# A change to a kernel

A Trainium2 kernel in raw Bass. Each change is traced through the code before it is run; then its result is given, and at the end why.

## The inputs

From the reference program:

~~~python
D_MODEL = 1024
BATCH = 1
SEQ = 256
DEPTH = 1
HEAD_DIM = 64
HEADS_DIFF = 4
HEADS_MOBA = 8
N_HEADS_TOTAL = HEADS_DIFF + HEADS_MOBA
DIFF_WIDTH = HEADS_DIFF * 2 * HEAD_DIM
MOBA_WIDTH = HEADS_MOBA * HEAD_DIM
MIX_WIDTH = DIFF_WIDTH + MOBA_WIDTH
IN_PROJ_WIDTH = 3 * MIX_WIDTH
DIFF_Q_BLOCK = 128
MOBA_BLOCK = 256
MOBA_TOPK = 3
MOBA_Q_CHUNK = 16
NUM_BUCKETS = 32
MAX_DISTANCE = 2048
N_GROUPS = 4
EXPERTS_PER_GROUP = 8
N_EXPERTS = N_GROUPS * EXPERTS_PER_GROUP
EXPERTS_PER_TOKEN = 2
EXPERT_HIDDEN = 256
DISPATCH_CHUNK = 256
RMS_EPS = 1e-6
NEG_INF = -1e30
DEPTH_2 = 2
N_A = DEPTH_2 // 2
N_B = DEPTH_2 - N_A
EXPAND = 2
D_INNER = EXPAND * D_MODEL
SSM_HEAD_DIM = 64
SSM_HEADS = D_INNER // SSM_HEAD_DIM
HEADS_PER_GROUP = SSM_HEADS // N_GROUPS
D_STATE = 128
CONV_K = 4
CONV_DIM = D_INNER + 2 * N_GROUPS * D_STATE
IN_PROJ_DIM = 2 * D_INNER + 2 * N_GROUPS * D_STATE + SSM_HEADS
CHUNK = 128
DT_MIN = 0.001
DT_MAX = 0.1
SB_HEAD_DIM = 64
SB_BLOCK = 128
def setup_inputs(seed=0):
    out = dict(first_inputs(seed))
    for name, value in second_inputs(seed + 1).items():
        if name != "x":
            out[name + "_2"] = value
    return out
def setup_inputs(seed=0):
    import zlib
    import numpy as np
    out = dict(_drawn_inputs(seed))
    spreads = {}
    factors = {'lambda_q1': 8.0,
     'moba_q_g': 3.306,
     'moba_k_g': 3.092,
     'm_conv_b_2': 6.623,
     'm_D_2': 2.779,
     'kv_norm_2': 4.254,
     'k_norm_2': 8.0,
     's_norm_2': 4.474,
     'q_norm_2': 8.0,
     'ple_norm_2': 6.426}
    for name, (base, spread) in spreads.items():
        noise = np.random.default_rng([zlib.crc32(name.encode()), seed]).standard_normal(out[name].shape)
        drawn = base * np.exp(spread * noise) if base else spread * noise
        out[name] = __import__('jax').numpy.asarray(drawn.astype(out[name].dtype))
    for name, factor in factors.items():
        out[name] = (out[name] * factor).astype(out[name].dtype)
    return out
~~~

## The kernel

This version passes the check below. Parts that the changes do not touch are left out, as marked.

~~~python
import math
from contextlib import ExitStack
import numpy as np
import concourse.bass as bass
from concourse import mybir
F32 = mybir.dt.float32
R32 = mybir.dt.float32r
I32 = mybir.dt.int32
ALU = mybir.AluOpType
ACT = mybir.ActivationFunctionType
AX = mybir.AxisListType
P = 128
D = 1024
S = 256
TT = S // P
KT = D // P
HD = 64
DIFF_HEADS, MOBA_HEADS = 4, 8
UNITS = DIFF_HEADS + MOBA_HEADS
MAPS = 2 * DIFF_HEADS + MOBA_HEADS
BUCKETS, MAX_DISTANCE = 32, 2048
EXPERTS, GROUPS, PER_GROUP, HIDDEN = 32, 4, 8, 256
SLOTS = 32
QUAD = 4
QUADS = EXPERTS // QUAD
D_INNER, SSM_HEADS, CONV_K = 2048, 32, 4
CONV_TILES = 24
SB_HEADS = 16
# ... lines 29 to 31 left out
RING = 12
UNIT = 2048
UNITS_A = 16
# ... lines 35 to 37 left out
HT_HI_SLOT = 3
ARENA = 19776
# ... lines 40 to 65 left out
    at, col = {}, 0
    for name in CONSTS:
        at[name] = (col, parts[name].shape[1])
        col += parts[name].shape[1]
    return np.concatenate([np.asarray(parts[n], np.float32) for n in CONSTS], 1), at
def two_blocks(nc, d, out):
# ... lines 72 to 74 left out
    with ctx:
# ... lines 76 to 79 left out
        base = -(-nc.sbuf_base // 64) * 64
# ... lines 81 to 84 left out
        ring, ring_r = twin("ring", [P, RING, UNIT], 0)
        arena, arena_r = twin("arena", [P, ARENA], RING * UNIT)
        hT, hT_lo = twin("hT", [P, KT, S], RING * UNIT + ARENA)
        hT_hi = ring_r[:, HT_HI_SLOT, :].rearrange("p (a b) -> p a b", a=KT)
# ... lines 89 to 95 left out
        ga = sb("ga", [P, KT])
        headp = sb("headp", [P, 3, SSM_HEADS])
# ... lines 98 to 100 left out
        pbuf = sb("pbuf", [P, TT, 256])
        counts_i = sb("counts_i", [P, 2], I32)
        banks = [ctx.enter_context(nc.psum_tensor(f"bank{i}", [P, 512], F32)) for i in range(8)]
# ... lines 104 to 123 left out
        def over(ap, *dims):
            n = ap.shape[1]
            return ap.unsqueeze(2).to_broadcast([P, n, dims[0]])
        def repeat(ap, n):
            return ap.unsqueeze(1).to_broadcast([P, n, ap.shape[1]])
        def cols(ap, n):
            return ap.rearrange("p (a b) -> p a b", a=n)
# ... lines 131 to 133 left out
        A = Arena()
# ... lines 135 to 147 left out
        u_sb, tab, onehot = A(384), A(UNITS), A(384)
# ... lines 149 to 184 left out
        E_.at = 16896
# ... lines 186 to 188 left out
        K = Arena()
# ... lines 190 to 194 left out
        hT2, hT2_lo = K.twin(KT, S)
# ... lines 196 to 202 left out
        bias_dram = nc.dram_tensor("bias_rows", (UNITS, 384), F32, kind="Internal").ap()
        hi_a, lo_a, hi_w, lo_w, hi_turned, lo_turned, turned2, hi_turned2, lo_turned2, yT_hi_ready, yT_lo_ready, tap_ready = map(
            sem, ("hi_a", "lo_a", "hi_w", "lo_w", "hi_turned", "lo_turned", "turned2", "hi_turned2", "lo_turned2",
                  "yT_hi_ready", "yT_lo_ready", "tap_ready"))
        x_loaded, const_loaded, rows_loaded, small_loaded, lam_loaded = map(sem, (
            "x_loaded", "const_loaded", "rows_loaded", "small_loaded", "lam_loaded"))
        tab_loaded, ones_set, u_ps, u_ready, u_stored, hank_loaded = map(sem, (
            "tab_loaded", "ones_set", "u_ps", "u_ready", "u_stored", "hank_loaded"))
        full_a = [sem(f"full_a{i}") for i in range(RING)]
# ... lines 212 to 214 left out
        gains_ps, gains_ready, lam_sum, lam_exp = map(sem, (
            "gains_ps", "gains_ready", "lam_sum", "lam_exp"))
        ss_ready, hn_ready, turn_ps, turned, x_ready = map(sem, (
            "ss_ready", "hn_ready", "turn_ps", "turned", "x_ready"))
        proj_act, proj_dve, qkT_ps, qkT_ready = map(sem, ("proj_act", "proj_dve", "qkT_ps", "qkT_ready"))
        logits_ps, nmax_ready, probs_ready, w_ready, wT_ps, wT_ready, pv_ps, sqd_ready, y_ready = map(
# ... lines 221 to 240 left out
        ssy_ready, yn_ready, yT_ps, yT_ready, xd_ready = map(sem, (
            "ssy_ready", "yn_ready", "yT_ps", "yT_ready", "xd_ready"))
        p_loaded, pT_ps, pT_ready, sig_ready = map(sem, ("p_loaded", "pT_ps", "pT_ready", "sig_ready"))
        projb_act, projb_dve, qkTb_ps, qkTb_ready = map(sem, (
            "projb_act", "projb_dve", "qkTb_ps", "qkTb_ready"))
        zz_ps, ln_ready, sp_ready, suf_ps, we_ready, wm_ready, ob_ps, o_ready = map(sem, (
# ... lines 247 to 254 left out
        units_a = [wide(w_in, c, h) for c in range(6) for h in range(2)]
# ... lines 256 to 267 left out
        AT_KV = len(units_b)
        units_b += [wide(d["w_kv_2"], c, h) for c in range(4) for h in range(2)]
        units_b += [wide(d["s_in_2"][0], c, h) for c in range(4) for h in range(2)]
        AT_SOUT = len(units_b)
# ... lines 272 to 283 left out
        def a_slot(n):
            return 4 + (n % SHORT - UNITS_A % SHORT) % SHORT
# ... lines 286 to 289 left out
        SPLIT = [n for n in range(UNITS_B) if n not in (AT_PLE0 + 1, AT_PLE1 + 1)]
        H_KV, H_MOUT = SPLIT.index(AT_KV), SPLIT.index(AT_MOUT)
        H_PLE0, H_SOUT, H_PLE1 = SPLIT.index(AT_PLE0), SPLIT.index(AT_SOUT), SPLIT.index(AT_PLE1)
        class WeightsA:
            split, slot, used, hi_ready, lo_ready = range(UNITS_A), a_slot, used_a, hi_a, lo_a
            def full(n):
                return full_a[a_slot(n)], 16 * (n // SHORT + 1)
        class WeightsB:
            split, slot, used, hi_ready, lo_ready, full = SPLIT, b_slot, used_b, hi_w, lo_w, b_full
# ... lines 299 to 306 left out
        SPLIT_TURNS = [0, 1, 3, 4, 5, 6, 7]
# ... lines 308 to 310 left out
        block = ctx.enter_context(nc.Block())
        @block.sync
        def _(sp):
# ... lines 314 to 319 stand in the diff
                at = GAIN[name]
# ... lines 321 to 327 stand in the diff
                    for i, m in enumerate(("lambda_q1", "lambda_k1", "lambda_q2", "lambda_k2")):
# ... lines 329 to 334 stand in the diff
                      .then_inc(small_loaded, 16)
                    sp.dma_start(wr[:, :, 0:GROUPS], d["router_group"][0].rearrange("(p k) n -> p k n", k=KT))\
                      .then_inc(small_loaded, 16)
                    for g in range(GROUPS):
                        sp.dma_start(wr[:, :, GROUPS + PER_GROUP * g:GROUPS + PER_GROUP * (g + 1)],
                                     d["router_expert"][0, g].rearrange("(p k) n -> p k n", k=KT))\
# ... lines 341 to 343 left out
                if n == 8:
                    sp.wait_ge(u_ready, 1)
                    sp.dma_start(bias_dram, u_sb[0:UNITS, :]).then_inc(u_stored, 16)
                if n == 10:
                    sp.wait_ge(u_stored, 16)
                    sp.dma_start(hank, bass.AP(bias_dram.tensor, 0, [[1, P], [384, UNITS], [1, 256]]))\
                      .then_inc(hank_loaded, 16)
                if n >= SHORT:
                    sp.wait_ge(used_a, n - SHORT + 1)
                sp.dma_start(cols(ring[:, a_slot(n), :], 4), units_a[n]).then_inc(full_a[a_slot(n)], 16)
            for j, (v, e) in enumerate(QUAD_UNITS):
                sp.wait_ge(used_a, UNITS_A - SHORT + j + 1 if j < SHORT else min(UNITS_A, UNITS_A - 4 + j - SHORT + 1))
                sp.dma_start(ring[:, e_slot(j), :], v[e]).then_inc(full_a[e_slot(j)], 16)
            sp.wait_ge(npass_ready, 1)
# ... lines 358 to 360 left out
            with sp.Fori(1, npass * QUADS) as q:
                for j, (v, e) in enumerate(QUAD_UNITS):
                    sp.wait_ge(used_e, q * RING + (j + 1 - RING))
                    src = v[bass.ds((q % QUADS) * QUAD + e, 1)].rearrange("e p n -> (e p) n")
                    sp.dma_start(ring[:, e_slot(j), :], src).then_inc(full_a[e_slot(j)], 16)
            for n in range(UNITS_B):
                if n < SHORT:
                    sp.wait_ge(used_e, first_free + n)
                else:
                    sp.wait_ge(used_b, n - SHORT + 1)
                dst = cols(ring[:, b_slot(n), :], 2 if n in (AT_PLE0 + 1, AT_PLE1 + 1) else 4)
                sp.dma_start(dst, units_b[n]).then_inc(full_b[n % SHORT], 16)
            sp.wait_ge(x_ready, 24)
            sp.dma_start(out[0].rearrange("(t p) n -> p t n", p=P), x[:, :, :]).then_inc(out_stored, 16)
            sp.wait_ge(out_stored, 16)
        @block.scalar
        def _(act):
            chain = [0]
            def link(ins):
                chain[0] += 1
                ins.then_inc(act_step, 1)
                act.wait_ge(act_step, chain[0])
# ... lines 383 to 390 left out
            def squares(i, halves=(0, 1)):
                for half in halves:
                    for t in range(TT):
                        if i == 0:
                            act.wait_ge(x_loaded, 16 * TT)
                        else:
                            act.wait_ge(x_ready, 4 * i - 4 + 2 * half + t + 1)
                        at = (slice(None), t, slice(512 * half, 512 * half + 512))
                        act.activation(hn[at], x[at], ACT.Square, accum_out=ss[:, i, half, t:t + 1])\
                           .then_inc(ss_ready, 1)
            def hi(*hs, of=WeightsB):
                for h in hs:
                    act.wait_ge(*of.full(of.split[h]))
                    if h >= 4:
                        act.wait_ge(of.used, of.split[h - 4] + 1)
                    act.activation(w_hi(h), ring[:, of.slot(of.split[h]), :], ACT.Copy).then_inc(of.hi_ready, 1)
            def turned_hi(i, halves=(0, 1)):
                for n in range(2 * halves[0], 2 * halves[-1] + 2):
                    half, t = n // 2, n % 2
# ... lines 410 to 417 stand in the diff
            act.activation(lame[:, :], lame[:, :], ACT.Exp).then_inc(lam_exp, 1)
            hi(2, 3, of=WeightsA)
            def project(kinds, used, at, c_act, c_dve, t_ps, t_ready, sq, v, gate, turned_to, i, h0=0,
                        of=WeightsB):
                j = 0
                n_v = n_g = 0
                act.wait_ge(rs_ready, i + 1)
                pend = None
                def copy_turned(jj, dst, gain):
                    for t in range(TT):
                        act.wait_ge(t_ps, 2 * jj + t + 1)
                        src, to = cols(banks[4 + t][:, :], 4), dst[:, :, P * t:P * t + P]
                        if gain is None:
                            act.activation(to, src, ACT.Copy).then_inc(t_ready, 1)
                        else:
                            act.activation(to, src, ACT.Identity, scale=gain).then_inc(t_ready, 1)
                for c, kind in enumerate(kinds):
                    hi(h0 + 2 * c + 4, of=of)
                    act.wait_ge(used, at + 2 * c + 2)
                    for t in range(TT):
                        bank = banks[2 * (c % 2) + t]
                        if kind == "qk":
                            if j >= 1 and t == 0:
                                act.wait_ge(c_dve, 2 * j)
                            act.activation(sq[:, t, :], bank[:, :], ACT.Square, scale=rs[:, i, t:t + 1])\
                               .then_inc(c_act, 1)
                        elif kind == "v":
                            act.activation(v[:, t, 512 * n_v:512 * n_v + 512], bank[:, :], ACT.Identity,
                                           scale=rs[:, i, t:t + 1]).then_inc(c_act, 1)
                        else:
                            act.activation(gate[:, t, 512 * n_g:512 * n_g + 512], bank[:, :], ACT.Silu,
                                           scale=rs[:, i, t:t + 1])\
                               .then_inc(c_act, 1)
                    n_v += kind == "v"
                    n_g += kind == "gate"
                    hi(h0 + 2 * c + 5, of=of)
                    if pend is not None:
                        copy_turned(*pend)
                        pend = None
                    if kind == "qk":
                        pend = (j, *turned_to[j])
                        j += 1
                if pend is not None:
                    copy_turned(*pend)
            act.wait_ge(gains_ready, 3)
# ... lines 463 to 500 left out
            with act.Fori(0, npass) as r:
                for n in range(4):
# ... lines 503 to 505 left out
                    t, half = n // 2, n % 2
                    act.activation(selwT[:, 4 * half:4 * half + 4, P * t:P * t + P],
                                   cols(banks[6 + n % 2][:, :], 4), ACT.Copy).then_inc(selT_ready, 1)
                with act.Fori(0, QUADS) as g:
# ... lines 510 to 516 left out
                            act.activation(sg[:, e - 1, :], banks[4 + (e - 1) % 2][:, 0:64], ACT.Silu)\
                               .then_inc(silu_ready, 1)
                    act.wait_ge(fold_ps, q * QUAD + 2 * QUAD)
                    act.activation(sg[:, 3, :], banks[5][:, 0:64], ACT.Silu).then_inc(silu_ready, 1)
# ... lines 521 to 530 stand in the diff
            act.wait_ge(dtw_ready, 1)
            act.activation(dtl, dtw, ACT.Ln).then_inc(dtl_ready, 1)
            def xc_silu(ci):
# ... lines 534 to 601 left out
            def embed(i):
                act.wait_ge(pT_ps, i + 1)
                act.activation(pT, cols(banks[6][:, :], 2), ACT.Copy).then_inc(pT_ready, 1)
            def sigmoids(i, at, c):
                act.wait_ge(rs_ready, 4 + 2 * i)
                act.wait_ge(used_b, at + 3 + 2 * c)
                for t in range(TT):
                    if c == 1:
# ... lines 610 to 620 stand in the diff
            hi(H_PLE0 + 1, H_PLE0 + 2)
            squares(3, (1,))
            turned_hi(4, (1,))
# ... lines 624 to 631 stand in the diff
            hi(H_KV + 3)
            for n in range(4):
                half, t = n // 2, n % 2
                at = (slice(None), slice(4 * half, 4 * half + 4), slice(P * t, P * t + P))
                act.wait_ge(turned2, n + 1)
                act.activation(hT2_hi[at], hT2[at], ACT.Copy).then_inc(hi_turned2, 1)
            project(["qk", "qk", "v", "v", "qk", "qk", "gate", "gate"], used_b, AT_KV, projb_act, projb_dve,
# ... lines 639 to 645 left out
            for h in range(SB_HEADS):
                act.wait_ge(zz_ps, h + 1)
                link(act.activation(absz[:, h % 2, :], banks[h % 4][:, 0:384], ACT.Abs))
                if h >= 2:
                    act.wait_ge(sp_ready, h - 1)
                link(act.activation(expz[:, h % 2, :], absz[:, h % 2, :], ACT.Exp, scale=-1.0))
# ... lines 652 to 660 stand in the diff
            hi(H_PLE1 + 1)
            turned_hi(7, (0,))
            hi(H_PLE1 + 2)
            squares(5, (1,))
            turned_hi(7, (1,))
            hi(H_PLE1 + 3)
# ... lines 667 to 669 left out
        def _(pool):
# ... lines 671 to 677 left out
            def link(ins):
                chain[0] += 1
                ins.then_inc(pool_step, 1)
                pool.wait_ge(pool_step, chain[0])
            def rsqrt(dst, src, eps, ready, step, done):
                pool.wait_ge(ready, step)
                link(pool.tensor_scalar(dst, src, eps, None, ALU.add))
                pool.tensor_tensor(dst, dst, C("neghalf")[:, 0:src.shape[1]], ALU.pow).then_inc(done, 1)
# ... lines 686 to 691 left out
            def project(i, hs, hr, hsum, hroot):
                for j in range(4):
                    for t in range(TT):
                        v = hr[:, t, :]
                        pool.wait_ge(hsum, 2 * j + t + 1)
                        link(pool.tensor_scalar(v, hs[:, t, :], EPS * HD, None, ALU.add))
                        link(pool.tensor_tensor(v, v, C("neghalf"), ALU.pow))
                        pool.tensor_scalar(v, v, rs[:, i, t:t + 1], None, ALU.mult).then_inc(hroot, 1)
# ... lines 700 to 706 left out
            for k in range(8):
                c, g = k // 4, k % 4
                y = ym[:, c, 512 * g:512 * g + 512]
                pool.wait_ge(xt_ready, k + 1)
                if k == 0:
# ... lines 712 to 719 stand in the diff
                        pool.wait_ge(intra_ps, k)
                    pool.tensor_tensor(cols(xdte, 8), cols(xdt[:, k % 2, :], 8),
                                       over(toend[:, 8 * g:8 * g + 8], HD), ALU.mult).then_inc(xdte_ready, 1)
                for b in range(2):
# ... lines 724 to 729 stand in the diff
                y_z(j)
            rsqrt(rsy[:, 0:4], ssy[:, 0:4], EPS * 512, ssy_ready, 5, rsy_ready)
            rsqrt(rsy[:, 4:8], ssy[:, 4:8], EPS * 512, ssy_ready, 8, rsy_ready)
            norm(3)
            norm(4)
            project(4, hss_b, hrs_b, hssb_ready, hrsb_ready)
            norm(5)
        @block.vector
        def _(dve):
            chain = [0]
            def link(ins):
                chain[0] += 1
                ins.then_inc(dve_step, 1)
                dve.wait_ge(dve_step, chain[0])
            dve.memset(tab[BUCKETS:BUCKETS + 1, :], 1.0).then_inc(ones_set, 1)
            for i, (dst, n) in enumerate(((gcol, 95), (ccol, 96))):
                dve.wait_ge(gains_ps, i + 1)
                dve.tensor_copy(dst[:, 0:n], banks[4 + i][:, 0:n]).then_inc(gains_ready, 1)
            def norm(i, permuted=False):
                for t in range(TT):
                    dve.wait_ge(rs_ready, i + 1)
                    src, dst = x[:, t, :], hn[:, t, :]
                    if permuted:
                        src, dst = src.rearrange("p (j k) -> p k j", k=KT), cols(dst, KT)
                    dve.tensor_scalar(dst, src, rs[:, i, t:t + 1], None, ALU.mult)\
                       .then_inc(hn_ready, 1)
            def lo(*hs, of=WeightsB):
                for h in hs:
                    slot = of.slot(of.split[h])
# ... lines 759 to 784 stand in the diff
            lo(0, of=WeightsA)
            turn(0, G("norm1"), split=True)
            lo(1, of=WeightsA)
# ... lines 788 to 792 left out
            dve.tensor_scalar(ga[:, 0:4], G("sub", 1).to_broadcast([P, 4]), 1.0 - LAMBDA_INIT, None, ALU.mult)\
               .then_inc(gains_ready, 1)
            dve.wait_ge(gains_ready, 3)
# ... lines 796 to 804 left out
            dve.wait_ge(u_ps, 1)
            dve.tensor_copy(u_sb[0:UNITS, :], banks[7][0:UNITS, 0:384]).then_inc(u_ready, 1)
            lo(2, 3, of=WeightsA)
            def project(kinds, c_act, c_dve, t_ps, sq, qk, hs, hr, hsum, hroot, h0=0, of=WeightsB):
                j = 0
                for c, kind in enumerate(kinds):
                    lo(*([h0 + 2 * c + 3] if c else []), h0 + 2 * c + 4, of=of)
                    if kind != "qk":
                        continue
                    if j >= 2:
                        dve.wait_ge(t_ps, 2 * (j - 1))
                    for t in range(TT):
                        dve.wait_ge(c_act, 2 * c + t + 1)
                        dve.tensor_reduce(hs[:, t, :], cols(sq[:, t, :], 8), AX.X, ALU.add).then_inc(hsum, 1)
                    for t in range(TT):
                        dve.wait_ge(hroot, 2 * j + t + 1)
                        dve.tensor_tensor(cols(qk[:, j % 2, t, :], 8), cols(banks[2 * (c % 2) + t][:, :], 8),
                                          over(hr[:, t, :], HD), ALU.mult).then_inc(c_dve, 1)
                    j += 1
                lo(h0 + 2 * len(kinds) + 3, of=of)
            project(["qk", "qk", "v", "qk", "qk", "v"], proj_act, proj_dve, qkT_ps,
                    sq_a, qk_a, hss, hrs, hss_ready, hrs_ready, of=WeightsA)
# ... lines 827 to 855 left out
            def outputs(u):
# ... lines 857 to 862 left out
                else:
# ... lines 864 to 866 left out
                    for t in range(TT):
                        ins = dve.tensor_scalar(y_a[:, t, 512 + HD * h:512 + HD * h + HD],
                                                bank[:, 128 * t:128 * t + HD], prec[:, m, t:t + 1], None, ALU.mult)
                ins.then_inc(y_ready, 1)
            maxima(0)
            for u in range(UNITS + 2):
                if u + 1 < UNITS:
                    maxima(u + 1)
                if u < UNITS:
# ... lines 876 to 882 stand in the diff
                    xv = x[:, t, 512 * c:512 * c + 512]
                    dve.tensor_tensor(xv, banks[bank0 + t][:, :], xv, ALU.add).then_inc(x_ready, 1)
            for c in range(2):
                add_product(c, 2 * c, used_a, 12 + 2 * c + 2)
            dve.wait_ge(x_ready, 4)
            norm(1, permuted=True)
            turn(2, g2)
# ... lines 890 to 895 left out
            dve.tensor_tensor(gex, gl, over(gmx, 4), ALU.subtract).then_inc(gsub_ready, 1)
# ... lines 897 to 913 left out
            dve.tensor_tensor(m2, m2, m1, ALU.subtract).then_inc(edif_ready, 1)
# ... lines 915 to 941 left out
            with dve.Fori(0, npass) as r:
# ... lines 943 to 950 left out
                for t in range(TT):
                    dve.tensor_tensor(cols(selw[:, t, :], EXPERTS), cols(sel[:, t, :], EXPERTS),
                                      over(wsel[:, t, :], SLOTS), ALU.mult).then_inc(sel_ready, 1)
                with dve.Fori(0, QUADS) as g:
                    q = r * QUADS + g
                    for b in range(2):
                        dve.wait_ge(gather_ps, q * 2 + (b + 1))
                        dve.tensor_tensor(xg[:, 4 * b:4 * b + 4, :], cols(banks[4 + b][:, :], 4),
                                          over(g2[:, 4 * b:4 * b + 4], P), ALU.mult).then_inc(xg_ready, 1)
# ... lines 960 to 970 left out
            for half in range(2):
                for t in range(TT):
                    dve.tensor_copy(x[:, t, 512 * half:512 * half + 512], banks[2 * t + half][:, :])\
                       .then_inc(x_ready, 1)
            dve.wait_ge(x_ready, 8)
            def turned_y(j):
                c, g = TAIL_ORDER[j] // 4, TAIL_ORDER[j] % 4
                dve.wait_ge(yT_ps, j + 1)
                dve.tensor_tensor(yT[:, 4 * g:4 * g + 4, P * c:P * c + P], cols(banks[6 + j % 2][:, :], 4),
                                  over(gcol[:, 48 + 4 * g:52 + 4 * g], P), ALU.mult).then_inc(yT_ready, 1)
            def low_y(j):
# ... lines 982 to 984 left out
                dve.tensor_tensor(yT_lo[at], yT[at], yT_hi[at].bitcast(F32), ALU.subtract).then_inc(yT_lo_ready, 1)
# ... lines 986 to 1007 left out
            def conv(ci):
                dve.wait_ge(tap_ready, ci + 1)
                c = XBC_ORDER[ci]
                for tap in range(CONV_K - 2, -1, -1):
                    lag = CONV_K - 1 - tap
                    for k in range(4):
                        tile = 4 * c + k
                        src = banks[2 * (ci % 2) + k // 2][:, 256 * (k % 2):256 * (k % 2) + 256 - lag]
# ... lines 1016 to 1026 left out
            dve.tensor_tensor(toend, banks[5][:, 64:96], acum[:, 0, :], ALU.subtract).then_inc(acum_ready, 1)
# ... lines 1028 to 1030 left out
            def y_out(k):
# ... lines 1032 to 1034 left out
                dve.wait_ge(xd_ready, k + 1)
# ... lines 1036 to 1042 left out
            for k in range(8):
# ... lines 1044 to 1050 left out
                dve.tensor_tensor(cols(xdt[:, k % 2, :], 8), cols(banks[k % 2][:, :], 8),
                                  over(dtb[:, c, 8 * g:8 * g + 8], HD), ALU.mult).then_inc(xdt_ready, 1)
# ... lines 1053 to 1079 left out
            def gated(i, c):
                for t in range(TT):
# ... lines 1082 to 1084 left out
                    dve.tensor_tensor(xv, xv, pret[:, t, :], ALU.add).then_inc(x_ready, 1)
            turn(4, G("ple0"), split=True, halves=(0,))
            lo(H_PLE0 + 1, H_PLE0 + 2)
            add_product(1, 2, used_b, AT_MOUT + 8)
# ... lines 1089 to 1096 stand in the diff
            for n in range(4):
                half, t = n // 2, n % 2
                at = (slice(None), slice(4 * half, 4 * half + 4), slice(P * t, P * t + P))
                dve.wait_ge(hi_turned2, n + 1)
                dve.tensor_tensor(hT2_lo[at], hT2[at], hT2_hi[at].bitcast(F32), ALU.subtract).then_inc(lo_turned2, 1)
            project(["qk", "qk", "v", "v", "qk", "qk", "gate", "gate"], projb_act, projb_dve,
                    qkTb_ps, sq_b, qk_b, hss_b, hrs_b, hssb_ready, hrsb_ready, H_KV)
# ... lines 1104 to 1116 left out
            def take(h):
                dve.wait_ge(ob_ps, h + 1)
                dve.wait_ge(projb_act, 16)
                for t in range(TT):
# ... lines 1121 to 1126 stand in the diff
            for h in range(SB_HEADS):
                softplus(h)
                if h >= 1:
# ... lines 1130 to 1141 stand in the diff
            turn(7, G("ple1"), split=True, halves=(0,))
            lo(H_PLE1 + 2)
            add_product(1, 2, used_b, AT_SOUT + 4)
            turn(7, G("ple1"), split=True, halves=(1,))
            lo(H_PLE1 + 3)
# ... lines 1147 to 1149 left out
        def _(pe):
            ident = C("ident")
            def turn(i, wait, src=hn, bank0=6, halves=(0, 1)):
                for n in range(2 * halves[0], 2 * halves[-1] + 2):
                    half, t = n // 2, n % 2
# ... lines 1155 to 1166 stand in the diff
                    pe.wait_ge(of.lo_ready, h + 1)
                    if ready is not None:
# ... lines 1169 to 1174 stand in the diff
                            pe.matmul(banks[bank0 + t][:, :], a, wh[:, k, :], start=kt == 0, stop=False)
                            pe.matmul(banks[bank0 + t][:, :], a, wl[:, k, :], start=False, stop=False)
                            ins = pe.matmul(banks[bank0 + t][:, :], b, wh[:, k, :], start=False,
                                            stop=kt == n_kt - 1)
                    ins.then_inc(of.used, 1)
            pe.wait_ge(const_loaded, 16)
# ... lines 1181 to 1192 stand in the diff
                n_qk = [sum(k == "qk" for k in kinds[:c + 1]) for c in range(len(kinds))]
                def turn_qk(jj):
                    for t in range(TT):
                        pe.wait_ge(c_dve, 2 * jj + t + 1)
                        if jj >= 1:
                            pe.wait_ge(t_ready, 2 * (jj - 1) + t + 1)
                        for p in range(4):
                            ins = pe.transpose(banks[4 + t][:, P * p:P * p + P], qk[:, jj % 2, t, P * p:P * p + P],
                                               ident)
                        ins.then_inc(t_ps, 1)
                for c, kind in enumerate(kinds):
                    if c >= 2:
                        pe.wait_ge(c_act, 2 * (c - 1))
                        if n_qk[c - 2]:
                            pe.wait_ge(c_dve, 2 * n_qk[c - 2])
                    multiply(c, 2 * (c % 2))
                    if pend is not None:
                        turn_qk(pend)
                        pend = None
                    if kind == "qk":
                        pend = j
# ... lines 1214 to 1222 stand in the diff
            pe.wait_ge(proj_dve, 8)
            pe.wait_ge(qkT_ready, 8)
            def logits(u):
# ... lines 1226 to 1237 left out
            for u in range(UNITS + 1):
# ... lines 1239 to 1249 left out
                if u >= 1:
                    v = u - 1
                    pe.wait_ge(wT_ready, v + 1)
                    if v >= 2:
                        pe.wait_ge(y_ready, v - 1)
                    bank, w = banks[5 + v % 2], wT[:, v % 2, :]
                    at, n = (128 * v, 128) if v < DIFF_HEADS else (512 + HD * (v - DIFF_HEADS), HD)
                    pe.matmul(bank[:, 0:n], w[:, 0:128], v_a[:, 0, at:at + n], start=True, stop=True)
# ... lines 1258 to 1266 stand in the diff
                    pe.matmul(banks[2 * t + half][:, :], ident, x[:, t, 512 * half:512 * half + 512],
                              start=True, stop=True)
            turn(2, lambda n: (hn_ready, n % 2 + 1))
            pe.wait_ge(turned, 12)
# ... lines 1271 to 1287 left out
            with pe.Fori(0, npass) as r:
                for n in range(4):
                    t, half = n // 2, n % 2
# ... lines 1291 to 1300 left out
                with pe.Fori(0, QUADS) as g:
# ... lines 1302 to 1324 left out
                    for e in range(QUAD):
                        if e >= 2:
                            pe.wait_ge(h_ready, q * QUAD + (e + 3))
                        for i in range(2):
                            slot = e_slot(2 * e + i)
                            pe.wait_ge(full_a[slot], q * 16 + e_full(slot))
# ... lines 1331 to 1340 left out
                    for e in range(QUAD):
                        pe.wait_ge(full_a[e_slot(8 + e)], q * 16 + e_full(e_slot(8 + e)))
# ... lines 1343 to 1356 left out
                    for half in range(2):
                        pe.wait_ge((dn0_ready, dn1_ready)[half], q + 2)
# ... lines 1359 to 1364 left out
            pe.wait_ge(lo_turned, 12)
# ... lines 1366 to 1441 left out
            for k in range(8):
                if k + 1 < 8:
                    step_in(k + 1)
                if k < 6:
                    c, half = 1 + k // 2, k % 2
# ... lines 1447 to 1454 left out
            for j, k in enumerate(TAIL_ORDER):
                c, g = k // 4, k % 4
                if j in (4, 6):
                    product(yT_hi, yT_lo, 0, AT_MOUT + j // 2 - 2, 1, ready=(yT_lo_ready, j - 4),
                            n_kt=16, kt0=2 * j - 8)
# ... lines 1460 to 1468 left out
            def turn_p(i):
                pe.wait_ge(p_loaded, 16 * (i + 1))
                for kp in range(2):
                    for t in range(TT):
                        ins = pe.transpose(banks[6][:, 256 * kp + P * t:256 * kp + P * t + P],
                                           pbuf[:, t, P * kp:P * kp + P], ident)
# ... lines 1475 to 1482 stand in the diff
                    if c == 1:
                        pe.wait_ge(turned, 20 + 12 * i)
                    for t in range(TT):
# ... lines 1486 to 1494 left out
            turn(4, lambda n: (x_ready, 8 + n + 1), src=x, halves=(0,))
            product(yT_hi, yT_lo, 2, AT_MOUT + 6, 2, n_kt=16, kt0=8)
            embedding(0, AT_PLE0, 8)
            product(hT_hi, hT_lo, 2, AT_PLE0 + 3, 1, n_kt=KT)
            turn(5, lambda n: (x_ready, 12 + n + 1), src=x, bank0=4, halves=(0,))
# ... lines 1500 to 1507 stand in the diff
                else:
                    product(hT2_hi, hT2_lo, bank0, AT_KV + 2 * c, 2, ready=(lo_turned2, 0))
            project(["qk", "qk", "v", "v", "qk", "qk", "gate", "gate"], multiply,
# ... lines 1511 to 1528 left out
            def outputs(h):
                pe.wait_ge(we_ready, h + 1)
                if h >= 2:
                    pe.wait_ge(o_ready, h - 1)
# ... lines 1533 to 1538 left out
            scores(1)
            for h in range(SB_HEADS):
                if h + 2 < SB_HEADS:
                    scores(h + 2)
# ... lines 1543 to 1552 stand in the diff
            pe.wait_ge(pT_ready, 2)
            turn(7, lambda n: (x_ready, 16 + n + 1), src=x, halves=(0,))
            product(hT_hi, hT_lo, 2, AT_SOUT + 3, 1, n_kt=KT, kt0=4)
            embedding(1, AT_PLE1, 16)
            product(hT_hi, hT_lo, 2, AT_PLE1 + 3, 2)
# ... lines 1558 to 1575 left out
~~~

## The check

Each version is built for the chip and then run in the instruction-level simulator with its race detector on. The run must end, and the outputs must be finite and agree with the reference within bounds. A version can fail by a data race, a semaphore race, a deadlock, NaN or inf, wrong values, a read of memory that it has not written, or a refusal by the build. The simulator fills memory that was never written with NaN and refuses most reads of bytes that still belong to an earlier tile. The race detector takes semaphore waits and drains, with what follows from them, as order. Queue order serves between TensorE's matmuls and transposes, except in the row-tile case below; on another engine it does not order a compute instruction's write after an earlier compute instruction's read, whatever the distance. It also counts as data races, when nothing orders them, two engines on one PSUM bank and 32-partition quadrant, reads included; two matmuls from different row tiles of one tiling mode into one bank and quadrant; and two Pool instructions in which different Q7 cores both read or both write the same 16 partitions, the cores being counted from each operand's start partition. A wait on an engine's compute instruction covers its earlier compute instructions. Most reads of SBUF or PSUM bytes last written under another tensor's name are refused, padding included.

## Change 1, to the kernel above

~~~diff
--- before.py
+++ after.py
@@ -314,6 +314,7 @@
             xin = d["x"][0].rearrange("(t p) n -> t p n", p=P)
             for t in range(TT):
                 sp.dma_start(x[:, t, :], xin[t]).then_inc(x_loaded, 16)
+            sp.dma_start(cols(ring[:, a_slot(0), :], 4), units_a[0]).then_inc(full_a[a_slot(0)], 16)
             sp.dma_start(consts[:, :], d["consts"]).then_inc(const_loaded, 16)
             for name, n in (("dq", "diff_q_g"), ("dk", "diff_k_g"), ("mq", "moba_q_g"), ("mk", "moba_k_g"),
                             ("sq", "q_norm_2"), ("sk", "k_norm_2")):
@@ -321,7 +322,7 @@
                 sp.dma_start(cols(rows_a[at:at + 1, :], 2), bass.AP(d[n].tensor, 0, [[HD, 1], [0, 2], [1, HD]]))\
                   .then_inc(rows_loaded, 16)
             sp.dma_start(rows_a[GAIN["sub"]:GAIN["sub"] + 1, :], d["diff_sub_g"]).then_inc(rows_loaded, 16)
-            for n in range(UNITS_A):
+            for n in range(1, UNITS_A):
                 if n == 2:
                     sp.dma_start(tab[0:BUCKETS, :], d["rel_bias"]).then_inc(tab_loaded, 16)
                     sp.dma_start(onehot[0:BUCKETS + 1, :], d["onehot"]).then_inc(tab_loaded, 16)
@@ -329,6 +330,7 @@
                         sp.dma_start(lamv[:, i, :], d[m].to_broadcast([P, HD])).then_inc(lam_loaded, 16)
                     sp.wait_ge(rows_loaded, 16 * ROW_LOADS)
                 if n == 6:
+                    sp.dma_start(pbuf[:, :, :], d["p_2"][0, 0].rearrange("(t p) n -> p t n", p=P)).then_inc(p_loaded, 16)
                     for i, m in enumerate(("m_dt_bias_2", "m_A_log_2", "m_D_2")):
                         sp.dma_start(headp[:, i, :], d[m].to_broadcast([P, SSM_HEADS])).then_inc(small_loaded, 16)
                     sp.dma_start(g2[:, :], d["norm2_g"].rearrange("o (p k) -> (o p) k", k=KT))\
@@ -410,8 +412,8 @@
                     at = (slice(None), slice(4 * half, 4 * half + 4), slice(P * t, P * t + P))
                     act.wait_ge(turned, 4 * i + n + 1)
                     act.activation(hT_hi[at], hT[at], ACT.Copy).then_inc(hi_turned, 1)
+            hi(0, of=WeightsA)
             squares(0)
-            hi(0, of=WeightsA)
             turned_hi(0)
             hi(1, of=WeightsA)
             act.wait_ge(lam_sum, 1)
@@ -521,10 +523,12 @@
                     act.wait_ge(dn0_ps, q + 1)
                     act.wait_ge(scatter_ps, q + 1)
                     act.activation(dn[:, 0:512], banks[6][:, :], ACT.Copy).then_inc(dn0_ready, 1)
-            squares(2)
-            act.wait_ge(x_ready, 8)
-            hi(0, 1, 2, 3)
+            squares(2, (0,))
+            hi(0)
+            squares(2, (1,))
+            hi(1)
             turned_hi(3)
+            hi(2, 3)
             act.activation(negA, headp[:, 1, :], ACT.Exp).then_inc(a_ready, 1)
             act.wait_ge(dta_ready, 1)
             act.activation(dtu, dta, ACT.Exp, scale=-1.0).then_inc(dtu_ready, 1)
@@ -610,11 +614,8 @@
                         act.wait_ge(x_ready, 12 + 8 * i + t + 1)
                     act.activation(sig[:, t, :], banks[2 * c + t][:, :], ACT.Sigmoid,
                                    scale=rs[:, 3 + 2 * i, t:t + 1]).then_inc(sig_ready, 1)
-            def load_p(i):
-                act.dma_start(pbuf[:, :, :], d["p_2"][i, 0].rearrange("(t p) n -> p t n", p=P)).then_inc(p_loaded, 16)
-            load_p(0)
             embed(0)
-            load_p(1)
+            act.dma_start(pbuf[:, :, :], d["p_2"][1, 0].rearrange("(t p) n -> p t n", p=P)).then_inc(p_loaded, 16)
             squares(3, (0,))
             hi(H_PLE0)
             turned_hi(4, (0,))
@@ -624,8 +625,9 @@
             hi(H_PLE0 + 3, H_KV)
             sigmoids(0, AT_PLE0, 0)
             squares(4, (0,))
-            hi(H_KV + 1, H_KV + 2)
+            hi(H_KV + 1)
             turned_hi(5, (0,))
+            hi(H_KV + 2)
             sigmoids(0, AT_PLE0, 1)
             squares(4, (1,))
             turned_hi(5, (1,))
@@ -652,9 +654,11 @@
                 act.activation(lnz[:, h % 2, :], expz[:, h % 2, :], ACT.Ln, bias=1.0).then_inc(ln_ready, 1)
                 if h >= 2:
                     weights(h - 2)
+                if h == 14:
+                    turned_hi(6, (0,))
             weights(SB_HEADS - 2)
             weights(SB_HEADS - 1)
-            turned_hi(6)
+            turned_hi(6, (1,))
             hi(H_PLE1)
             embed(1)
             squares(5, (0,))
@@ -712,8 +716,6 @@
                     pool.wait_ge(small_loaded, 16 * SMALL_LOADS)
                     pool.wait_ge(cb_ready, 2)
                     pool.wait_ge(decay_ready, 1)
-                pool.tensor_tensor(cols(y, 8), cols(y, 8), over(headp[:, 2, 8 * g:8 * g + 8], HD), ALU.mult)\
-                    .then_inc(xd_ready, 1)
                 if c == 0:
                     pool.wait_ge(xdt_ready, k + 1)
                     if k >= 1:
@@ -724,6 +726,8 @@
                     pool.wait_ge(dec_ready, 2 * k + b + 1)
                     v = cols(seg[:, k % 2, 512 * b:512 * b + 512], 4)
                     pool.tensor_tensor(v, v, repeat(cb[:, c, P * g:P * g + P], 4), ALU.mult).then_inc(m_ready, 1)
+                pool.tensor_tensor(cols(y, 8), cols(y, 8), over(headp[:, 2, 8 * g:8 * g + 8], HD), ALU.mult)\
+                    .then_inc(xd_ready, 1)
                 for j in {2: [0], 3: [1], 5: [2], 6: [4], 7: [3, 5]}.get(k, []):
                     y_z(j)
             for j in (6, 7):
@@ -759,26 +763,28 @@
                     dve.wait_ge(of.hi_ready, h + 1)
                     dve.tensor_tensor(ring_r[:, slot, :], ring[:, slot, :], w_hi(h).bitcast(F32), ALU.subtract)\
                        .then_inc(of.lo_ready, 1)
+            def part(n):
+                return slice(None), slice(4 * (n // 2), 4 * (n // 2) + 4), slice(P * (n % 2), P * (n % 2) + P)
+            def low(i, n):
+                dve.wait_ge(hi_turned, 4 * SPLIT_TURNS.index(i) + n + 1)
+                dve.tensor_tensor(hT_lo[part(n)], hT[part(n)], hT_hi[part(n)].bitcast(F32), ALU.subtract)\
+                   .then_inc(lo_turned, 1)
             def turn(i, gain, second=None, split=False, bank0=6, halves=(0, 1)):
-                def at(n):
-                    return slice(None), slice(4 * (n // 2), 4 * (n // 2) + 4), slice(P * (n % 2), P * (n % 2) + P)
-                def low(n):
-                    dve.wait_ge(hi_turned, 4 * SPLIT_TURNS.index(i) + n + 1)
-                    dve.tensor_tensor(hT_lo[at(n)], hT[at(n)], hT_hi[at(n)].bitcast(F32), ALU.subtract)\
-                       .then_inc(lo_turned, 1)
                 for n in range(2 * halves[0], 2 * halves[-1] + 2):
                     half = n // 2
                     dve.wait_ge(turn_ps, 4 * i + n + 1)
                     src = cols(banks[bank0 + n % 2][:, :], 4)
-                    if second is not None:
-                        dve.tensor_tensor(hT2[at(n)], src, over(second[:, 4 * half:4 * half + 4], P), ALU.mult)\
-                           .then_inc(turned2, 1)
-                    dve.tensor_tensor(hT[at(n)], src, over(gain[:, 4 * half:4 * half + 4], P), ALU.mult)\
+                    dve.tensor_tensor(hT[part(n)], src, over(gain[:, 4 * half:4 * half + 4], P), ALU.mult)\
                        .then_inc(turned, 1)
                     if split and n > 2 * halves[0]:
-                        low(n - 1)
+                        low(i, n - 1)
                 if split:
-                    low(2 * halves[-1] + 1)
+                    low(i, 2 * halves[-1] + 1)
+                if second is not None:
+                    for n in range(2 * halves[0], 2 * halves[-1] + 2):
+                        half = n // 2
+                        dve.tensor_tensor(hT2[part(n)], cols(banks[bank0 + n % 2][:, :], 4),
+                                          over(second[:, 4 * half:4 * half + 4], P), ALU.mult).then_inc(turned2, 1)
             def G(name, n=KT):
                 return gcol[:, GAIN[name]:GAIN[name] + n]
             dve.wait_ge(gains_ready, 2)
@@ -876,7 +882,7 @@
                     combine(u)
                 if u >= 2:
                     outputs(u - 2)
-            turn(1, ga, split=True)
+            turn(1, ga, split=True, bank0=3)
             def add_product(c, bank0, used, at):
                 dve.wait_ge(used, at)
                 for t in range(TT):
@@ -1089,8 +1095,9 @@
             turn(4, G("ple0"), split=True, halves=(1,))
             lo(H_PLE0 + 3, H_KV)
             gated(0, 0)
-            lo(H_KV + 1, H_KV + 2)
+            lo(H_KV + 1)
             turn(5, G("kv"), second=G("s_norm"), split=True, bank0=4, halves=(0,))
+            lo(H_KV + 2)
             gated(0, 1)
             turn(5, G("kv"), second=G("s_norm"), split=True, bank0=4, halves=(1,))
             lo(H_KV + 3)
@@ -1121,6 +1128,7 @@
                     ins = dve.tensor_tensor(o_b[:, t, HD * h:HD * h + HD], banks[4 + h % 2][:, HD * t:HD * t + HD],
                                             gate_b[:, t, HD * h:HD * h + HD], ALU.mult)
                 ins.then_inc(o_ready, 1)
+            link(dve.memset(ga[:, 0:4], 1.0))
             link(dve.memset(mask3, 0.0))
             for at in (0, 256):
                 link(dve.tensor_copy(mask3[:, at:at + P], C("strictmask")))
@@ -1130,12 +1138,16 @@
                     mask(h - 1)
                 if h >= 3:
                     take(h - 3)
+                if h == 13:
+                    turn(6, ga, split=False, halves=(0,))
+                if h == 15:
+                    low(6, 0)
+                    low(6, 1)
             mask(SB_HEADS - 1)
             take(SB_HEADS - 3)
             take(SB_HEADS - 2)
             take(SB_HEADS - 1)
-            link(dve.memset(ga[:, 0:4], 1.0))
-            turn(6, ga, split=True)
+            turn(6, ga, split=True, halves=(1,))
             lo(H_PLE1)
             add_product(0, 0, used_b, AT_SOUT + 2)
             lo(H_PLE1 + 1)
@@ -1155,12 +1167,15 @@
                     pe.wait_ge(*wait(n))
                     if n >= 2 or i >= 1:
                         pe.wait_ge(turned, 4 * i + n - 1)
+                    if i == 5 and n >= 2:
+                        pe.wait_ge(turned2, n - 1)
                     for k in range(4):
                         kt = 4 * half + k
                         ins = pe.transpose(banks[bank0 + n % 2][:, P * k:P * k + P],
                                            src[:, t, P * kt:P * kt + P], ident)
                     ins.then_inc(turn_ps, 1)
-            def product(hi, low, bank0, u0, n_units, ready=None, n_kt=None, kt0=0, of=WeightsB):
+            def product(hi, low, bank0, u0, n_units, ready=None, n_kt=None, kt0=0, of=WeightsB,
+                        middle=None):
                 n_kt = n_kt or 4 * n_units
                 for i in range(n_units):
                     h = of.split.index(u0 + i)
@@ -1169,6 +1184,8 @@
                         pe.wait_ge(ready[0], ready[1] + 2 * i + 2)
                     wh, wl = cols(w_hi(h), 4), cols(ring_r[:, of.slot(u0 + i), :], 4)
                     for t in range(TT):
+                        if t == 1 and middle is not None:
+                            middle()
                         for k in range(4):
                             kt = kt0 + 4 * i + k
                             a, b = hi[:, kt, P * t:P * t + P], low[:, kt, P * t:P * t + P]
@@ -1181,12 +1198,13 @@
             pe.wait_ge(rows_loaded, 16 * ROW_LOADS)
             pe.transpose(banks[4][:, 0:95], rows_a[0:95, :], ident[0:95, 0:95]).then_inc(gains_ps, 1)
             pe.transpose(banks[5][:, 0:96], rows_c[0:96, :], ident[0:96, 0:96]).then_inc(gains_ps, 1)
-            turn(0, lambda n: (x_loaded, 16 * TT), src=x)
-            pe.wait_ge(tab_loaded, 32)
-            pe.wait_ge(ones_set, 1)
-            pe.wait_ge(turned, 4)
-            pe.matmul(banks[7][0:UNITS, 0:384], tab[0:BUCKETS + 1, :], onehot[0:BUCKETS + 1, :],
-                      start=True, stop=True).then_inc(u_ps, 1)
+            turn(0, lambda n: (x_loaded, 16 * TT), src=x, halves=(0,))
+            def bias_rows():
+                pe.wait_ge(tab_loaded, 32)
+                pe.wait_ge(ones_set, 1)
+                pe.wait_ge(turned, 4)
+                pe.matmul(banks[7][0:UNITS, 0:384], tab[0:BUCKETS + 1, :], onehot[0:BUCKETS + 1, :],
+                          start=True, stop=True).then_inc(u_ps, 1)
             def project(kinds, multiply, c_act, c_dve, t_ps, t_ready, qk):
                 j = 0
                 pend = None
@@ -1214,9 +1232,15 @@
                         j += 1
                 if pend is not None:
                     turn_qk(pend)
-            pe.wait_ge(gains_ready, 3)
-            project(["qk", "qk", "v", "qk", "qk", "v"],
-                    lambda c, bank0: product(hT_hi, hT_lo, bank0, 2 * c, 2, ready=(lo_turned, 0), of=WeightsA),
+            def multiply_a(c, bank0):
+                if c == 0:
+                    product(hT_hi, hT_lo, bank0, 0, 1, ready=(lo_turned, 0), n_kt=KT, of=WeightsA,
+                            middle=lambda: turn(0, lambda n: (x_loaded, 16 * TT), src=x, halves=(1,)))
+                    product(hT_hi, hT_lo, bank0, 1, 1, ready=(lo_turned, 2), n_kt=KT, kt0=4, of=WeightsA,
+                            middle=bias_rows)
+                else:
+                    product(hT_hi, hT_lo, bank0, 2 * c, 2, of=WeightsA)
+            project(["qk", "qk", "v", "qk", "qk", "v"], multiply_a,
                     proj_act, proj_dve, qkT_ps, qkT_ready, qk_a)
             pe.wait_ge(hank_loaded, 16)
             pe.wait_ge(proj_act, 12)
@@ -1258,9 +1282,11 @@
                     pe.matmul(bank[:, 128:128 + n], w[:, 128:256], v_a[:, 0, at:at + n], start=True, stop=False)
                     pe.matmul(bank[:, 128:128 + n], w[:, 256:384], v_a[:, 1, at:at + n], start=False, stop=True)\
                       .then_inc(pv_ps, 1)
-            turn(1, lambda n: (y_ready, UNITS))
-            for c in range(2):
-                product(hT_hi, hT_lo, 2 * c, 12 + 2 * c, 2, ready=(lo_turned, 4), of=WeightsA)
+            turn(1, lambda n: (y_ready, DIFF_HEADS), bank0=3, halves=(0,))
+            product(hT_hi, hT_lo, 0, 12, 1, ready=(lo_turned, 4), n_kt=KT, of=WeightsA,
+                    middle=lambda: turn(1, lambda n: (y_ready, UNITS), bank0=3, halves=(1,)))
+            product(hT_hi, hT_lo, 0, 13, 1, ready=(lo_turned, 6), n_kt=KT, kt0=4, of=WeightsA)
+            product(hT_hi, hT_lo, 2, 14, 2, of=WeightsA)
             pe.wait_ge(x_ready, 4)
             for t in range(TT):
                 for half in range(2):
@@ -1475,8 +1501,8 @@
                 ins.then_inc(pT_ps, 1)
             def embedding(i, at, x_from):
                 base = 12 + 12 * i
-                product(hT_hi, hT_lo, 0, at, 1, ready=(lo_turned, base), n_kt=KT)
-                turn(4 + 3 * i, lambda n: (x_ready, x_from + n + 1), src=x, halves=(1,))
+                product(hT_hi, hT_lo, 0, at, 1, ready=(lo_turned, base), n_kt=KT,
+                        middle=lambda: turn(4 + 3 * i, lambda n: (x_ready, x_from + n + 1), src=x, halves=(1,)))
                 pe.wait_ge(*b_full(at + 1))
                 w = cols(ring[:, b_slot(at + 1), :], 2)
                 for c in range(2):
@@ -1500,8 +1526,8 @@
             product(hT_hi, hT_lo, 2, AT_PLE0 + 4, 1, n_kt=KT, kt0=4)
             def multiply(c, bank0):
                 if c == 0:
-                    product(hT_hi, hT_lo, bank0, AT_KV, 1, ready=(lo_turned, 16), n_kt=KT)
-                    turn(5, lambda n: (x_ready, 12 + n + 1), src=x, bank0=4, halves=(1,))
+                    product(hT_hi, hT_lo, bank0, AT_KV, 1, ready=(lo_turned, 16), n_kt=KT,
+                            middle=lambda: turn(5, lambda n: (x_ready, 12 + n + 1), src=x, bank0=4, halves=(1,)))
                     product(hT_hi, hT_lo, bank0, AT_KV + 1, 1, ready=(lo_turned, 18), n_kt=KT, kt0=4)
                 elif c < 4:
                     product(hT_hi, hT_lo, bank0, AT_KV + 2 * c, 2, ready=(lo_turned, 16))
@@ -1543,10 +1569,13 @@
                 suffix(h)
                 if h >= 2:
                     outputs(h - 2)
+                if h == 12:
+                    turn(6, lambda n: (o_ready, SB_HEADS // 2), halves=(0,))
             outputs(SB_HEADS - 2)
             outputs(SB_HEADS - 1)
-            turn(6, lambda n: (o_ready, SB_HEADS))
-            product(hT_hi, hT_lo, 0, AT_SOUT, 2, ready=(lo_turned, 20))
+            product(hT_hi, hT_lo, 0, AT_SOUT, 1, ready=(lo_turned, 20), n_kt=KT,
+                    middle=lambda: turn(6, lambda n: (o_ready, SB_HEADS), halves=(1,)))
+            product(hT_hi, hT_lo, 0, AT_SOUT + 1, 1, ready=(lo_turned, 22), n_kt=KT, kt0=4)
             pe.wait_ge(turned, 28)
             turn_p(1)
             product(hT_hi, hT_lo, 2, AT_SOUT + 2, 1, n_kt=KT)
~~~

### Trace

1. The hunks in order.
 - SP: the `units_a[0]` load moves ahead of `consts`; the loop starts at 1 (`full_a[a_slot(0)]`). The first `pbuf` load moves to SP at `n == 6` (`p_loaded`).
 - ACT: `hi(0)` goes before `squares(0)`; `squares(2)`, `hi` and `turned_hi(3)` are regrouped; only the second `pbuf` load stays on ACT; the `hi(H_KV + 2)` order changes; `turned_hi(6)` is split around `h == 14`.
 - Pool: the `headp` multiply (`xd_ready`) moves below the `m_ready` work.
 - DVE: `low` and `part` are hoisted; the `hT2` writes come after the turn loop; `turn(1)` uses banks 3 and 4; `lo(H_KV + 2)` moves; `turn(6)` is split and its `ga` memset is earlier.
 - PE: `turn` gains a `turned2` wait; `product` gains `middle`; turns 0, 1, 4, 5, 6 and 7 have their second half inside a product; `bias_rows` becomes a middle call; the `gains_ready` 3 wait is removed.

2. SP loads. The early load targets `ring[:, a_slot(0), :]` with `full_a[a_slot(0)]`, and the loop's `range(1, UNITS_A)` does not issue it again, so the count for unit 0 is still 16. The slot is 4 or above by `return 4 + (...)`, clear of `HT_HI_SLOT = 3`. It is the ring's first use, so no earlier reader exists.

3. `pbuf`. Could the two loads overlap on `p_loaded`? PE `turn_p(0)` waits 16. ACT issues the second load after `embed(0)`, whose `act.wait_ge(pT_ps, 1)` follows the transposes that read `pbuf` and themselves waited for 16. `pbuf` has its own `sb("pbuf", ...)`. The reload is ordered behind the last read, and the 32 count cannot be met early.

4. ACT start. `hi(0, of=WeightsA)` waits `full_a` 16, produced by a DMA with no wait before it, then increments `hi_a`. `squares(0)` follows on `x_loaded`. Then `turned_hi(0)` takes n = 0..3, each waiting for `turned` at n + 1 and incrementing `hi_turned`. Nothing here depends on PE's first product.

5. PE start. `turn(0, ..., halves=(0,))` runs n = 0 and 1 into banks 6 and 7, and `turn_ps` becomes 2. No wait on `turned` applies, since n < 2 and i = 0. Then `project` calls `multiply_a(0, 0)`, which calls `product(hT_hi, hT_lo, 0, 0, 1, ready=(lo_turned, 0), ..., middle=...)`.
 Inside `product`, i = 0: `pe.wait_ge(of.lo_ready, 1)`, then `pe.wait_ge(ready[0], ready[1] + 2 * i + 2)`, meaning `lo_turned` >= 2. Only afterwards comes the `for t` loop, where `middle()` is called at t = 1. That call contains `turn(0, ..., halves=(1,))`, the only source of `turn_ps` 3 and 4.

6. DVE start. `lo(0, of=WeightsA)` waits `hi_a` 1, met by step 4, and increments `lo_a`. Next is the unchanged `turn(0, G("norm1"), split=True)`, with default `halves=(0, 1)`, so n runs 0..3 in one call:
 - n = 0: waits `turn_ps` 1, writes `hT[part(0)]`, `turned` = 1. `n > 2 * halves[0]` is false, so no `low`.
 - n = 1: waits `turn_ps` 2, `turned` = 2, then `low(0, 0)` waits `hi_turned` 1 and gives `lo_turned` = 1.
 - n = 2: first `dve.wait_ge(turn_ps, 3)`. Only after that and its `hT` write does `low(0, 1)` come, which would give `lo_turned` = 2.

7. Does anything else supply one of the two counts? `lo_turned` is incremented only in `low`; the `hT2` low parts use `lo_turned2`. The other `low` calls, such as `low(6, 0)`, are later on the same DVE queue. `turn_ps` is incremented only in PE's `turn`, and PE's next call of it is the `middle`. PE issues its program in order, so it cannot reach the middle past the wait.
 The cycle closes: PE waits for `lo_turned` 2, which DVE gives only after `turn_ps` 3, which PE gives only after its own wait. DVE stands at `turn_ps` = 2 and PE at `lo_turned` = 1. ACT stands in `turned_hi(0)` at n = 2, for `turned` 3.

8. Is the same shape present elsewhere? `turn(1, ga, split=True, bank0=3)` is also one full call on DVE. PE's product for unit 12 waits `lo_turned` 4 + 2 = 6, while `low(1, 1)` comes after DVE's wait for `turn_ps` 7, which the middle would produce. That is a second cycle, never reached. Turns 4, 5 and 7 are split on DVE into `halves=(0,)` and `halves=(1,)` calls, where the final `if split: low(i, 2 * halves[-1] + 1)` releases the pair before the second half is needed.

9. `turn(6)`. The first DVE half has `split=False`, and at h = 15 `low(6, 0)` and `low(6, 1)` follow, so `lo_turned` reaches 22 = 20 + 2 before the middle is needed. This one has no such cycle. `SB_HEADS // 2` = 8 heads of 64 columns cover columns 0..511, which is half 0.

10. `turn(5)` with `hT2` writes after the loop. Banks 4 and 5 are read again by DVE for `second`, and PE's half 1 must not overwrite them first. The new `if i == 5 and n >= 2: pe.wait_ge(turned2, n - 1)` requires 1 for n = 2 and 2 for n = 3, matching the two `turned2` increments of half 0.

11. The removed `gains_ready` 3 wait: banks 4 and 5 are next written by `turn_qk`, behind `c_dve`. DVE issues those increments after its gain copies, and a wait on an engine's compute instruction covers its earlier compute instructions. The Pool move leaves one `xd_ready` increment per k; the surrounding lines of that use are partly left out.

12. Weighing. The cycle of steps 5 to 7 stands at the first product and depends on no timing: it holds on every schedule. Nothing earlier on the printed lines fails. The forecast is that the run stops with PE, DVE and ACT waiting on one another; the `turn(1)` cycle would be second.

Verdict before the run: it deadlocks (chance of passing: 2 in 100).

### Result

The version deadlocked.

~~~text
DeadlockException: Deadlock detected!
simulate(): machine quiescent with 58 timeline(s) still parked — deadlock:
  core 0 I-1341: parked on SemWait { wait: SyncWait { sync_type: semaphore, id: 245, ant_name: Some("hss_ready"), wait_mode: sem_ge_imm, wait_value: Some(1), wait_reg: None }, receive_overhead_ns: 35 }
  core 0 I-1598: parked on SemWait { wait: SyncWait { sync_type: semaphore, id: 154, ant_name: Some("turn_ps"), wait_mode: sem_ge_imm, wait_value: Some(3), wait_reg: None }, receive_overhead_ns: 7 }
[cut]
~~~

## Trying a fix

Steps 5 to 7 found this: the vector queue's unsplit `turn(0, ...)` stands at `turn_ps` 3, as I-1598 reports. I-1341 is the Pool waiting for `hss_ready` 1 behind it; the list is cut. The repair must release both first-half lows early, also in step 8's `turn(1, ...)`.

~~~diff
--- before.py
+++ after.py
@@ -790,5 +790,6 @@
             dve.wait_ge(gains_ready, 2)
             lo(0, of=WeightsA)
-            turn(0, G("norm1"), split=True)
+            turn(0, G("norm1"), split=True, halves=(0,))
+            turn(0, G("norm1"), split=True, halves=(1,))
             lo(1, of=WeightsA)
             for i, a in enumerate(("dq", "mq", "sq")):
@@ -883,5 +884,6 @@
                 if u >= 2:
                     outputs(u - 2)
-            turn(1, ga, split=True, bank0=3)
+            turn(1, ga, split=True, bank0=3, halves=(0,))
+            turn(1, ga, split=True, bank0=3, halves=(1,))
             def add_product(c, bank0, used, at):
                 dve.wait_ge(used, at)
~~~

Each first call now ends with both lows, so `lo_turned` reaches 2 and 6 before `turn_ps` 3 and 7 are awaited; the totals stay 4 and 8. ACT already converts part by part. The risks are faults hidden so far: the vector order around `hi(2, 3)`, the use of banks 3 and 4 in attention and of banks 6 and 7 around `turn(6)`, and the Pool reordering rest on left-out lines. A pass is more likely than not. Chance of passing: 77 in 100.

The patched version passed the check.

The pass confirms the cause and bears out the forecast; the patched version was not run on a chip. The two split calls cure the fault and keep both `middle` overlaps. They give up only DVE's one-part lag at the boundary: `low(0, 1)` and `low(1, 1)` now precede the third `hT` write of their turns. The part of the cause on `turn(1, ...)` was not tested alone. The forecast itself marks its risks as resting on left-out lines.

## Why change 1 failed

The rule comes from the code: each queue runs its waits in order, so what a consumer needs before its `middle` must be signalled before the producer waits for what that `middle` gives. The kernel before the change sent all four parts of turn 0 before its first product, so DVE's one-part lag did no harm.

A chip would hang too (not run): the Trainium skill's page "Debugging Trainium Hangs" names unsatisfiable semaphore waits as a cause.

The trace in hindsight. The forecast of the trace was right. Steps 5 to 7 decided it, and they hold.

Step 4 is false in "Nothing here depends on PE's first product": `turned_hi(0)` at n = 2 waits for `turned` 3, which needs `turn_ps` 3, issued by the `middle` inside that product. Step 7 itself places ACT there.

Step 8's second cycle is real by count, and was not reached. The patched version lacks it, since `turn(1, ...)` is split too and `low(1, 1)` comes before DVE's wait for `turn_ps` 7.

The `xd_ready` remark in step 11 rested partly on left-out lines. The patched version keeps the Pool move as it was and passes the check.

To carry over. When a producer's second half is moved inside a consumer that waits on the first half, count what the other engine has signalled before it waits for the second half; a loop that lags its signal by one iteration leaves the count one short.
